# A change to a kernel

A Trainium2 kernel in Tile. Each change is traced through the code before it is run; then its result is given, and at the end why.

## The inputs

From the reference program:

~~~python
D_MODEL = 2048
BATCH = 1
SEQ = 256
DEPTH = 1
HEAD_DIM = 128
N_HEADS = D_MODEL // HEAD_DIM
N_KV_HEADS = 4
ROPE_DIM = HEAD_DIM // 4
ROPE_THETA = 500000.0
N_IDX_HEADS = 16
IDX_DIM = 64
IDX_ROPE_DIM = IDX_DIM // 4
TOPK_MAX = 256
Q_BLOCK = 128
D_RNN = (4 * D_MODEL // 3) // 256 * 256
LRU_BLOCKS = 16
LRU_BLOCK = D_RNN // LRU_BLOCKS
CONV_WIDTH = 4
LRU_C = 8.0
D_FF = (8 * D_MODEL // 3 + 255) // 256 * 256
LN_EPS = 1e-5
DN_ALPHA = (2.0 * DEPTH) ** 0.25
DN_BETA = (8.0 * DEPTH) ** -0.25
IN_WIDTHS = (N_HEADS * HEAD_DIM, N_KV_HEADS * HEAD_DIM, N_KV_HEADS * HEAD_DIM,
             N_IDX_HEADS * IDX_DIM, IDX_DIM, N_IDX_HEADS, D_RNN, D_RNN, 2 * D_MODEL)
IN_TOTAL = sum(IN_WIDTHS)
kernel_name = "hybrid_dsa_rglru_macaron_deepnorm"
_drawn_inputs = setup_inputs
def setup_inputs(seed: int = 0) -> dict:
    key = jax.random.key(seed)
    ks = jax.random.split(key, 24)
    f32 = jnp.float32
    L = DEPTH
    def nrm(k, shape, fan_in, mult=1.0):
        return jax.random.normal(k, shape, f32) * (fan_in ** -0.5) * mult
    def gain(k):
        return 1.0 + 0.02 * jax.random.normal(k, (L, D_MODEL), f32)
    def bias(k, n):
        return 0.02 * jax.random.normal(k, (L, n), f32)
    u = jax.random.uniform(ks[13], (L, D_RNN), f32, minval=0.9, maxval=0.999)
    s = u ** (1.0 / LRU_C)
    lru_lambda = jnp.log(s) - jnp.log1p(-s)
    return {
        "x": jax.random.normal(ks[0], (BATCH, SEQ, D_MODEL), f32),
        "positions": jnp.tile(jnp.arange(SEQ, dtype=jnp.int32)[None, :], (BATCH, 1)),
        "ffn1_w_in": nrm(ks[1], (L, D_MODEL, 2 * D_FF), D_MODEL),
        "ffn1_w_out": nrm(ks[2], (L, D_FF, D_MODEL), D_FF, DN_BETA),
        "ln1_g": gain(ks[3]),
        "ln1_b": bias(ks[4], D_MODEL),
        "w_in": nrm(ks[5], (L, D_MODEL, IN_TOTAL), D_MODEL),
        "conv_w": nrm(ks[6], (L, CONV_WIDTH, D_RNN), CONV_WIDTH),
        "conv_b": bias(ks[7], D_RNN),
        "lru_wa": nrm(ks[8], (L, LRU_BLOCKS, LRU_BLOCK, LRU_BLOCK), LRU_BLOCK),
        "lru_ba": bias(ks[9], D_RNN),
        "lru_wx": nrm(ks[10], (L, LRU_BLOCKS, LRU_BLOCK, LRU_BLOCK), LRU_BLOCK),
        "lru_bx": bias(ks[11], D_RNN),
        "lru_lambda": lru_lambda,
        "w_attn_branch": nrm(ks[12], (L, N_HEADS * HEAD_DIM, D_MODEL), N_HEADS * HEAD_DIM),
        "w_rnn_branch": nrm(ks[14], (L, D_RNN, D_MODEL), D_RNN),
        "w_out": nrm(ks[15], (L, D_MODEL, D_MODEL), D_MODEL, DN_BETA),
        "ln2_g": gain(ks[16]),
        "ln2_b": bias(ks[17], D_MODEL),
        "ffn2_w_in": nrm(ks[18], (L, D_MODEL, 2 * D_FF), D_MODEL),
        "ffn2_w_out": nrm(ks[19], (L, D_FF, D_MODEL), D_FF, DN_BETA),
        "ln3_g": gain(ks[20]),
        "ln3_b": bias(ks[21], D_MODEL),
    }
def setup_inputs(seed=0):
    import zlib
    import numpy as np
    out = dict(_drawn_inputs(seed))
    spreads = {}
    factors = {'ln1_g': 2.724,
     'conv_b': 4.052,
     'lru_ba': 45.345,
     'lru_bx': 34.224,
     'ln2_g': 2.877,
     'ln2_b': 2.797,
     'ln3_g': 8.268,
     'ln3_b': 7.957}
    for name, (base, spread) in spreads.items():
        noise = np.random.default_rng([zlib.crc32(name.encode()), seed]).standard_normal(out[name].shape)
        drawn = base * np.exp(spread * noise) if base else spread * noise
        out[name] = __import__('jax').numpy.asarray(drawn.astype(out[name].dtype))
    for name, factor in factors.items():
        out[name] = (out[name] * factor).astype(out[name].dtype)
    return out
~~~

## The kernel

This version passes the check below. Parts that the changes do not touch are left out, as marked.

~~~python
from collections import deque
from contextlib import ExitStack, nullcontext
import concourse.bass as bass
import concourse.tile as tile
from concourse import mybir
from concourse._compat import with_exitstack
F32 = mybir.dt.float32
F32R = mybir.dt.float32r
I32 = mybir.dt.int32
AF = mybir.ActivationFunctionType
OP = mybir.AluOpType
AX = mybir.AxisListType.X
P = 128
S = 256
D = 2048
FF = 5632
NK = D // P
NKF = FF // P
NBK = NKF // 2
SEGS = ((0, 2), (2, 6), (6, 10), (10, 14), (14, 18), (18, 22))
NH = 16
NKV = 4
NIH = 16
RNN = 2560
NR = RNN // P
EPS = 1e-5
ALPHA = 2.0 ** 0.25
THETA = 500000.0
TOPK = 64
NEG = -1e30
TAKEN = -3e38
ATT_SCALE = 128.0 ** -0.5
WI_SCALE = 16.0 ** -0.5 * 64.0 ** -0.5
LRU_C = 8.0
GRP = 4
TPG = NR // GRP
COLS = {}
# ... lines 38 to 42 left out
NCOLS = _n
LAG = 2
U_BUFS = 53
Z_BUFS = 1
T_BUFS = 8
RAW_BUFS = 5
RAWF_BUFS = 3
WS_BUFS = 1
HL_BUFS = 5
AHEAD = 4
LOADS = 6
FORMS = ("p1q3", "p2", "q5p7", "q4p6")
PIECE = 1024
THREE = (1, 2, 3)
BANKS = {"c": (0, 1), "p1q3": (2, 0), "p2": (0,), "q5p7": (3,), "q4p6": (1, 2)}
FAST_A = (2, 3)
ONE_A = (3,)
def block_plan(chunks, fills, lead=2, n=4, late=True):
    plain = [("c", k) for q in range(n) if q not in chunks for k in (4 * q, 4 * q + 2)]
    forms = [(f, q) for q in chunks for f in FORMS]
    rest = ["o"] * fills
# ... lines 64 to 66 left out
    while plain or rest:
        for which in (plain, rest) if late else (rest, plain):
            if which:
                p = which.pop(0)
                slow.append((p, 0) if p == "o" else p)
    if not forms:
        return plan + slow
    step = len(forms) / (len(slow) + 1)
    n = 0
    for i, f in enumerate(forms):
        plan.append(f)
        while len(slow) > n and i + 1 >= (n + 1) * step:
            plan.append(slow[n])
            n += 1
    return plan
def layer_plans(third=(1, 3)):
    plans = [block_plan((), 0)] * 2
    plans += [block_plan(third, 2, 0)] + [block_plan(THREE if n == 4 else (1, 3), 2, 0) for n in (3, 4, 5)]
    plans += [block_plan(THREE, 4, 3)] * (NBK - 6)
    return plans
FILLS = [(g, nb, 2 * p) for g, (b0, b1) in enumerate(SEGS[:-1]) for nb in range(4) for p in range(b1 - b0)]
PLANS = layer_plans()
PLANS2 = layer_plans()
A_ORDER = (6, 7, None, 4, 5, 0, 1, 2, 3)
A_FAST = {b: () if b == 6 else ONE_A if b in (5, 1) else FAST_A for b in range(8)}
GATE_FAST = ((), (), (), (3,), FAST_A, FAST_A, (), ())
YA_FAST = ((), (0, 1), (0, 1), (0, 1))
YR_FAST = ((0, 1), (0, 1), (0,), (0,))
MG_FAST = ((), (0, 1), (0,))
YA_FORMS = (0, 1)
YR_FORMS = (0, 1)
MG_FORMS = (0, 1)
LAG_MG = (7, 3)
assert all(sum(f == "o" for p in q for f, _ in p) == len(FILLS) for q in (PLANS, PLANS2))
OUT_LAST = ([(nb, k) for nb in (0, 1) for k in (0, 2, 4)] + [(nb, 6) for nb in (0, 1)]
            + [(nb, k) for nb in (2, 3) for k in (0, 2, 4, 6)])
LAG_T = (7, 6)
LAG_LN = 4
WIDE = (4, 3, 2)
WARM = 10
LAG_ROPE = 5
def pairs(w):
    return w.rearrange("p (h q) -> p q h", h=2)
class Weights:
    def __init__(self, nc, pool, pieces, on_piece):
# ... lines 112 to 115 left out
        self.pieces = pieces
        self.raw = {}
        self.sums = {}
        self.hl = {}
        self.loaded = 0
        self.split = 0
        self.cur = -1
        self.limit = None
        self.off = 0
    def key(self, i):
        ap, form = self.pieces[i]
        return id(ap) if form else i
    def size(self, i):
        ap, form = self.pieces[i]
        return ap.shape[1] if not form else 512 if form == "p2" else PIECE
    def load_to(self, i, between=None):
        nc = self.nc
        while self.loaded <= min(i, len(self.pieces) - 1):
            ap, form = self.pieces[self.loaded]
            k = self.key(self.loaded)
            if k not in self.raw:
                n = ap.shape[1]
                if form:
                    t = self.fast_pool.tile([P, 2 * PIECE], F32, name=f"rf{self.loaded}", tag="rf", bufs=RAWF_BUFS)
                else:
                    t = self.pool.tile([P, PIECE], F32, name=f"raw{self.loaded}", tag="raw", bufs=RAW_BUFS)
                self.raw[k] = t
                if between:
                    between(self.loaded)
# ... lines 145 to 150 left out
    def prefetch(self, n):
        nc = self.nc
        done = self.loaded
        for i in range(self.loaded, len(self.pieces)):
            ap, form = self.pieces[i]
            if form and self.key(i) not in self.raw:
                self.loaded, n = i, n - 1
                self.load_to(i)
                if not n:
                    break
        self.loaded = done
    def operand(self, k, form):
        v = self.nc.vector
        b = self.raw[k].rearrange("p (r j c) -> p j r c", r=4, j=4)
        if form == "p1q3":
            t = self.fast_pool.tile([P, PIECE], F32, name=f"ws{self.split}", tag="ws", bufs=WS_BUFS)
            t = self.sums[k] = t.rearrange("p (f r c) -> p f r c", f=2, r=4)
            v.tensor_tensor(t, b[:, 0:4:3], b[:, 1:2].to_broadcast([P, 2, 4, P]), op=OP.add)
            return b[:, 0:4:3]
        t = self.sums[k]
        if form == "p2":
            v.tensor_tensor(b[:, 1], t[:, 1], b[:, 0], op=OP.add)
            return b[:, 2:3]
        if form == "q5p7":
            v.tensor_tensor(b[:, 0], b[:, 1], b[:, 2], op=OP.add)
            return t
        del self.sums[k]
        return b[:, 0:2]
    def split_to(self, i, step=PIECE):
        nc = self.nc
        while self.split <= min(i, len(self.pieces) - 1):
            form = self.pieces[self.split][1]
            self.load_to(self.split)
            k = self.key(self.split)
            if self.split in self.wides:
                h, l = ([self.wide() for _ in range(2)] for _ in range(2))
                for c in range(2):
                    src = self.raw[k][:, c * 512:(c + 1) * 512]
                    nc.scalar.activation(h[c], src, AF.Copy)
                    nc.vector.tensor_tensor(l[c], src, h[c], op=OP.subtract)
                self.hl[self.split] = (h, l)
                del self.raw[k]
                self.split += 1
                continue
            h, l = (self.pool.tile([P, PIECE], F32R, name=f"w{s}{self.split}", tag=f"w{s}", bufs=HL_BUFS)
                    for s in "hl")
            n = self.size(self.split)
            if form:
                parts = [(self.operand(k, form), *(x[:, :n].rearrange("p (f r c) -> p f r c", r=4, c=P)
                                                   for x in (h, l)))]
            else:
                parts = [tuple(x[:, q:min(n, q + step)] for x in (self.raw[k], h, l)) for q in range(0, n, step)]
            for src, hp, lp in parts:
                self.last_h = nc.scalar.activation(hp, src, AF.Copy)
                self.last = nc.vector.tensor_tensor(lp, src, hp, op=OP.subtract)
            self.hl[self.split] = (h, l)
            if form in (None, FORMS[-1]):
                del self.raw[k]
            self.split += 1
    def unit(self, n):
        if self.cur < 0 or self.off == self.size(self.cur):
            self.hl.pop(self.cur, None)
            self.cur += 1
            self.off = 0
            self.load_to(self.cur + AHEAD + LOADS)
            self.split_to(self.limit or self.cur + AHEAD)
            self.on_piece()
        h, l = self.hl[self.cur]
        o = self.off
        self.off += n
        assert self.off <= self.size(self.cur)
        if self.cur in self.wides:
            return pairs(h[o // 512]), pairs(l[o // 512])
        if n == P:
            return h[:, o:o + n], l[:, o:o + n]
        if n == 512:
            return pairs(h[:, o:o + n]), pairs(l[:, o:o + n])
        f, r = divmod(o // S, 2)
        return tuple(v[:, f * 512:(f + 1) * 512].rearrange("p (h r c) -> p r c h", h=2, r=2)[:, r] for v in (h, l))
class Background:
    def __init__(self):
        self.lanes = {}
    def add(self, lane, gen, width=1):
        self.lanes.setdefault(lane, [deque(), [], width])[0].append(gen)
    def step(self):
        for lane in list(self.lanes):
            queue, active, width = self.lanes[lane]
            for g in list(active):
                if next(g, StopIteration) is StopIteration:
                    active.remove(g)
            if len(active) < width and queue:
                g = queue.popleft()
                if next(g, StopIteration) is not StopIteration:
                    active.append(g)
    def busy(self, lane):
        return lane in self.lanes and bool(self.lanes[lane][0] or self.lanes[lane][1])
    def drain(self, *lanes):
        while any(self.busy(l) for l in lanes):
            self.step()
class Lazy:
    def __init__(self, n, per, make, ahead=1, early=0):
        self.n, self.per, self.make, self.ahead, self.early = n, per, make, ahead, early
        self.tiles = []
        self.made = 0
        self.halves = None
    def __len__(self):
        return self.n
    def __getitem__(self, k):
        while self.made < min(self.n // self.per, (k + self.early) // self.per + 1 + self.ahead):
            self.tiles += self.make(self.made)
            self.made += 1
        return self.tiles[k]
@with_exitstack
def tile_layer(ctx, tc, x_fm, x_tm, pos, f1a, f1o, wA, wki, wB, wG, lru, wab, wrb, wo, f2a, f2o,
               cols_d, ln1_g, ln1_b, ln2_g, ln2_b, ln3_g, ln3_b, out):
    nc = tc.nc
    pool = ctx.enter_context(tc.tile_pool(name="sb", bufs=1))
    spill = ctx.enter_context(tc.tile_pool(name="dr", bufs=1, space=bass.MemoryType.DRAM))
    psum = ctx.enter_context(tc.tile_pool(name="ps", bufs=1, space=bass.MemoryType.PSUM))
    ctx.enter_context(tc.manual_schedule(engines={mybir.EngineType.PE, mybir.EngineType.SP, mybir.EngineType.Pool}))
    V, A, T, G = nc.vector, nc.scalar, nc.tensor, nc.gpsimd
    count = [0]
    def name(s):
        count[0] += 1
        return f"{s}{count[0]}"
    def U(s="u", dt=F32):
        return pool.tile([P, 512], dt, name=name(s), tag="u", bufs=U_BUFS)
    def UHL(s):
        return U(s, F32R).rearrange("p (a t) -> p a t", a=2)
    def T1(s="t"):
        return temps.tile([P, S], F32, name=name(s), tag="t", bufs=T_BUFS)
    def SM(n, s="s", dt=F32):
        return pool.tile([P, 32], dt, name=name(s), tag="sm", bufs=21)[:, :n]
    def C(shape, s, dt=F32):
        return pool.tile(shape, dt, name=s)
    def MM():
        return psum.tile([P, 512], F32, name=name("mm"), tag="mm", bufs=4)
    def BP():
        return psum.tile([P, 512], F32, name=name("bp"), tag="bp", bufs=4)
    bg = Background()
    pieces = []
    def plain(aps):
        for ap in aps:
            for o in range(0, ap.shape[1], PIECE):
                pieces.append((ap[:, o:min(ap.shape[1], o + PIECE)], None))
    def block_pieces(ap, plan, fills=None, fo=None):
        chunk = {}
        for f, k in plan:
# ... lines 299 to 304 left out
            else:
                if k not in chunk:
                    chunk[k] = ap[:, k * 2048:(k + 1) * 2048]
                pieces.append((chunk[k], f))
    def ffn_pieces(fa, fo, plans):
        fills = iter(FILLS)
        for n, plan in enumerate(plans):
            block_pieces(fa[n], plan, fills, fo)
        for nb, k in OUT_LAST:
            k += 2 * SEGS[-1][0]
            plain([fo[nb][:, k * 512:k * 512 + PIECE]])
    wides = set()
    def wide(n):
        wides.update(range(len(pieces) - n, len(pieces)))
    ffn_pieces(f1a, f1o, PLANS)
    wide(WIDE[0])
    for i, b in enumerate(A_ORDER):
        if b is None:
            plain([wki])
# ... lines 324 to 327 left out
    RX, RG = 0, NR
# ... lines 329 to 350 left out
    W = Weights(nc, pool, pieces, bg.step)
    W.wide = lambda: U("wd", F32R)
    W.wides = wides
    W.fast_pool = ctx.enter_context(tc.tile_pool(name="f1", bufs=1))
    temps = ctx.enter_context(tc.tile_pool(name="t", bufs=1))
    xraw = [U("x") for _ in range(NK // 2)]
    def warm_up():
        raw, t = U("wu"), U("wu", F32R)
        V.memset(raw, 1.0)
        V.tensor_copy(t, raw)
        for _ in range(WARM):
            ps = BP()
            T.matmul(ps, t[:, :P], t, start=True, stop=True)
    warm_up()
    def load_x_fm(k2):
        nc.sync.dma_start(xraw[k2], x_fm[:, k2 * 512:(k2 + 1) * 512])
    def split_x(k2):
        r = []
        for c in range(2):
            src = xraw[k2][:, c * S:(c + 1) * S]
            hl = UHL("xs")
            A.activation(hl[:, 0], src, AF.Copy)
            V.tensor_tensor(hl[:, 1], src, hl[:, 0], op=OP.subtract)
            r.append(hl)
        return r
# ... lines 376 to 391 left out
    def col(k, i):
        o, w = COLS[k]
        return cols[:, o + i:o + i + 1]
# ... lines 395 to 402 left out
    def first_consts():
        V.tensor_scalar(ident, jp, 0.0, None, op0=OP.is_equal)
        yield
    def consts():
        V.tensor_scalar(tri, jp, 0.0, NEG, op0=OP.is_gt, op1=OP.mult)
# ... lines 408 to 414 left out
        for dst, turn, shift in ((sn, 0.0, 0.0), (cs, 0.25, 1.5707963267948966)):
# ... lines 416 to 418 left out
            V.tensor_scalar(k, k, 12582912.0, None, op0=OP.add)
            V.tensor_scalar(k, k, 12582912.0, None, op0=OP.subtract)
            V.scalar_tensor_tensor(r, k, -6.28125, ang, op0=OP.mult, op1=OP.add)
            V.scalar_tensor_tensor(r, k, -0.0019350051879882812, r, op0=OP.mult, op1=OP.add)
# ... lines 423 to 428 left out
    def recurrent_consts():
# ... lines 430 to 435 left out
        y = SM(NR)
        ya = SM(NR)
        n = SM(NR)
        yield
        V.tensor_scalar(y, lam, -1.0, 0.0, op0=OP.mult, op1=OP.max)
        V.tensor_scalar(n, lam, -1.0, None, op0=OP.mult)
        V.tensor_tensor(ya, lam, n, op=OP.max)
        yield
        V.tensor_scalar(ya, ya, 86.0, None, op0=OP.min)
        V.tensor_scalar(n, ya, 1.4426950408889634, 12582912.0, op0=OP.mult, op1=OP.add)
        V.tensor_scalar(n, n, 12582912.0, None, op0=OP.subtract)
        yield
        r = SM(NR)
        V.scalar_tensor_tensor(r, n, 0.693359375, ya, op0=OP.mult, op1=OP.subtract)
        V.scalar_tensor_tensor(r, n, -0.00021219444005469057, r, op0=OP.mult, op1=OP.add)
        e = SM(NR)
# ... lines 452 to 461 left out
        V.tensor_tensor(e, e, bi.bitcast(F32), op=OP.mult)
# ... lines 463 to 465 left out
        V.tensor_scalar(z, e, 2.0, None, op0=OP.add)
        V.reciprocal(z, z)
        V.tensor_tensor(z, z, e, op=OP.mult)
        yield
        V.tensor_tensor(z2, z, z, op=OP.mult)
# ... lines 471 to 477 left out
        V.tensor_tensor(q, q, z, op=OP.mult)
        V.scalar_tensor_tensor(q, q, 2.0, y, op0=OP.mult, op1=OP.add)
# ... lines 480 to 488 left out
    def later(gen, ins):
        while True:
            with tc.issue_after(ins):
                if next(gen, StopIteration) is StopIteration:
                    return
            yield
    def left(src, forms, k):
        s = U("sf")
        a = [v.rearrange("p (t c) -> p t c", t=2) for v in src]
        q = s.rearrange("p (f c) -> p f c", f=4)
        V.tensor_tensor(q[:, 0], a[0][:, 1], a[1][:, 1], op=OP.subtract)
        V.tensor_tensor(q[:, 2], a[0][:, 0], a[0][:, 1], op=OP.subtract)
        V.tensor_tensor(q[:, 1], q[:, 0], a[0][:, 0], op=OP.subtract)
        V.tensor_tensor(q[:, 3], a[1][:, 0], q[:, 1], op=OP.add)
        h, l = U("sh", F32R), U("sl", F32R)
        A.activation(h, s, AF.Copy)
        V.tensor_tensor(l, s, h, op=OP.subtract)
        forms[k] = h, l
    def left_x(forms):
        for q in THREE:
            for k in (2 * q, 2 * q + 1):
                left((xraw[k][:, :S], xraw[k][:, S:]), forms, k)
                yield
    def left_later(src, forms, k):
        yield
        left(src, forms, k)
    def left_again(x, forms, chunks, lag=0):
        for _ in range(lag):
            yield
        for k in (2 * q + r for q in chunks for r in range(2)):
            f = [T1(), T1()]
            for c in range(2):
                V.tensor_tensor(f[c], x[2 * k + c][:, 0], x[2 * k + c][:, 1], op=OP.add)
            if not lag:
                yield
            left(f, forms, k)
            yield
    xf = {}
    bg.add("main", later(first_consts(), W.last.ins))
    bg.add("main", later(left_x(xf), W.last.ins))
    bg.add("main", later(consts(), W.last.ins))
    Y = [[None] * 4 for _ in range(2)]
    def load_x():
        for _ in range(4):
            yield
        for nb in range(4):
            for t in range(2):
                Y[t][nb] = U("y")
                nc.sync.dma_start(Y[t][nb], x_tm[t * P:(t + 1) * P, nb * 512:(nb + 1) * 512])
            yield
        for nb in range(4):
            for t in range(2):
                A.activation(Y[t][nb], Y[t][nb], AF.Copy, scale=ALPHA)
                yield
    bg.add("y", load_x())
    def row(v, nb, s):
        t = U(s)
        G.dma_start(t, bass.AP(tensor=v.tensor, offset=v.offset + nb * 512, ap=[[0, P], [1, 512]]))
        return t
    def residual(g, b, away=None):
        for nb in range(4):
# ... lines 550 to 555 left out
            for t in range(2):
# ... lines 557 to 560 left out
                yield
    def mmB(ps, x, w, first, last):
        T.matmul(ps, w[0], x.rearrange("p a t -> p (a t)"), start=first, stop=False)
        T.matmul(ps[:, :S], w[1], x[:, 0], start=False, stop=last)
    def blockB(x):
        ps = BP()
        for k in range(len(x)):
            mmB(ps, x[k], W.unit(P), k == 0, k == len(x) - 1)
        return ps
    def three(ps, xh, xl, w, start, stop):
        ps = ps.rearrange("p (q h) -> p q h", h=2)
        T.matmul(ps, xh, w[0], start=start, stop=False)
        T.matmul(ps, xh, w[1], start=False, stop=False)
        T.matmul(ps, xl, w[0], start=False, stop=stop)
    def halves_of(x, t):
        return x[:, 0, t * P:(t + 1) * P], x[:, 1, t * P:(t + 1) * P]
    def tokens(ps, x, t, w, start, stop):
        three(ps, *halves_of(x, t), w, start, stop)
    def together(ops):
        ops = [(ps.rearrange("p (q h) -> p q h", h=2), *rest) for ps, *rest in ops]
        for ps, xh, xl, w, start, stop in ops:
            T.matmul(ps, xh, w[0], start=start, stop=False)
            T.matmul(ps, xl, w[0], start=False, stop=False)
        for ps, xh, xl, w, start, stop in ops:
            T.matmul(ps, xh, w[1], start=False, stop=stop)
# ... lines 586 to 602 left out
        first, last = {}, {}
# ... lines 604 to 612 left out
        for i, (form, k) in enumerate(plan):
# ... lines 614 to 630 left out
            def xop(i, t):
                return [tuple(x[4 * k + 2 * r + i][:, a, t * P:(t + 1) * P] for a in range(2)) for r in range(2)]
            def sop(i):
                return [tuple(v[:, i * P:(i + 1) * P] for v in fs[r]) for r in range(2)]
            def run(ps, ops, start, stop):
                return [(ps, *ops[r], W.unit(S), start and r == 0, stop and r == 1) for r in range(2)]
# ... lines 637 to 646 left out
        ps = [MM(), MM()]
        n = len(x)
        def half(t, k, w):
            tokens(ps[t], x[k], t, w, k == 0, k == n - 1)
# ... lines 651 to 670 left out
    def sumB(ps):
        t = T1()
        A.activation(t, ps[:, S:], AF.Copy)
        s = T1()
        V.tensor_tensor(s, ps[:, :S], t, op=OP.add)
        return s
    def split(dst, f):
        A.activation(dst[:, 0], f, AF.Copy)
        V.tensor_tensor(dst[:, 1], f, dst[:, 0], op=OP.subtract)
    stats = {}
    def new_stats(widths=(24, 24)):
        stats["st"] = [SM(30, "st")[:, :n] for n in widths]
    def y_add(ps, nb, t):
        y = Y[t][nb]
        V.scalar_tensor_tensor(y, ps[t], 0.5, y, op0=OP.mult, op1=OP.add)
        V.bn_stats(stats["st"][t][:, nb * 6:nb * 6 + 6], y)
    class Norm:
        last = False
# ... lines 689 to 701 left out
    class InnerNorm(Norm):
        def __init__(self, gk, bk, fast, after):
            self.gk, self.bk, self.fast, self.after = gk, bk, fast, after
            self.hs = Lazy(NK, 4, self.block, 1, 2)
            self.forms = {}
            self.hs.halves = self
        def half(self, t):
            with tc.high_priority():
                self.emit(t)
        def emit(self, t):
            if t == 0:
                self.first = [UHL("hs") for _ in range(8)]
                self.f = [[U("f") for _ in range(2)] if nb in self.fast else None
                          for nb in range(2)]
            for nb in range(2):
# ... lines 717 to 720 left out
                for j in range(4):
                    k = nb * 4 + j
                    fs = self.f[nb]
                    f = fs[j // 2][:, j % 2 * S + t * P:j % 2 * S + (t + 1) * P] if fs else T1()[:, :P]
                    h, l = (self.first[k][:, i, t * P:(t + 1) * P] for i in range(2))
                    src = ps[:, j * P:(j + 1) * P]
                    self.scaled(f, src, k, t == 1 and j % 2)
                    A.activation(h, f, AF.Copy)
                    V.tensor_tensor(l, f, h, op=OP.subtract)
                if t == 1 and self.f[nb]:
                    for c2, f in enumerate(self.f[nb]):
                        bg.add("left", left_later((f[:, :S], f[:, S:]), self.forms, 2 * nb + c2))
            if t == 1:
                self.hs.tiles = self.first
                self.hs.made = 2
        def norm(self, nb, t):
            y = Y[t][nb]
            V.tensor_scalar(y, y, self.mv[t], self.r[t], op0=OP.subtract, op1=OP.mult)
        def scaled(self, f, src, k, by_v):
            if by_v:
                V.tensor_scalar(f, src, col(self.gk, k), col(self.bk, k), op0=OP.mult, op1=OP.add)
            else:
                A.activation(f, src, AF.Identity, scale=col(self.gk, k), bias=col(self.bk, k))
        def out(self, k, hl, f, src):
            self.scaled(f, src, k, k % 2)
            split(hl, f)
        def block(self, nb):
            for t in range(2):
                self.norm(nb, t)
            hs = []
            for c2 in range(2):
# ... lines 752 to 758 left out
                for c in range(2):
                    hl = UHL("hs")
                    f = fs[:, c * S:(c + 1) * S] if fast else T1()
                    with tc.high_priority():
# ... lines 763 to 769 left out
    class OuterNorm(Norm):
        last = True
        def __init__(self, g, b):
            self.g, self.b, self.rows = g, b, []
        def load(self):
            for v in (self.g, self.b):
                t = W.fast_pool.tile([P, D], F32, name=name("row"), tag="rf", bufs=RAWF_BUFS)
                G.tensor_copy(t[:, :1], stats["st"][1][:, 6:7])
                for o in range(0, D, PIECE):
                    G.dma_start(t[:, o:o + PIECE], bass.AP(tensor=v.tensor, offset=v.offset + o, ap=[[0, P], [1, PIECE]]))
                self.rows.append([t[:, nb * 512:(nb + 1) * 512] for nb in range(4)])
            A.activation(SM(1), stats["st"][1][:, 6:7], AF.Sqrt)
        def finish(self):
# ... lines 783 to 785 left out
            for nb, o, w in ((0, 0, 512), (1, 0, S), (1, S, S)):
                ps = sums[nb, o] = BP()[:, :w]
                T.matmul(ps, ident, self.rows[1][nb][:, o:o + w], start=True, stop=False)
            def first(t, nb):
                y = Y[t][nb]
                V.scalar_tensor_tensor(y, y, self.mv[t], self.rows[0][nb], op0=OP.subtract, op1=OP.mult)
            def second(t, nb, o=0, w=512):
                y = Y[t][nb][:, o:o + w]
                V.scalar_tensor_tensor(y, y, self.r[t], self.rows[1][nb][:, o:o + w], op0=OP.mult, op1=OP.add)
                leave(t, nb, o, w)
            def leave(t, nb, o=0, w=512):
                nc.sync.dma_start(out[t * P:(t + 1) * P, nb * 512 + o:nb * 512 + o + w], Y[t][nb][:, o:o + w])
            for nb in range(4):
                first(0, nb)
            for nb in range(4):
                second(0, nb)
            diag = U("dg")[:, :P]
            A.activation(diag, ident, AF.Copy, scale=self.r[1])
            def by_pe(nb, o=0, w=512):
                ps, y = sums[nb, o], Y[1][nb][:, o:o + w]
                T.matmul(ps, diag, y, start=False, stop=True)
                A.activation(y, ps, AF.Copy)
            first(1, 0)
            first(1, 2)
            by_pe(0)
            second(1, 2)
            leave(1, 0)
            first(1, 1)
            by_pe(1, 0, S)
            by_pe(1, S, S)
            first(1, 3)
            second(1, 3, 0, S)
            second(1, 3, S, S)
            leave(1, 1)
    def last_blocks(x, done):
        n = len(x)
        def stats_of(*a):
            with tc.high_priority():
                done(*a)
        c = MM(), MM()
        late = {2: [], 3: []}
        for k in range(n):
            w = W.unit(512)
            tokens(c[0], x[k], 0, w, k == 0, k == n - 1)
            if k < 2:
                tokens(c[1], x[k], 1, w, k == 0, False)
            else:
                late[2].append(w)
# ... lines 834 to 839 left out
        for k in range(2, n):
            tokens(c[1], x[k], 1, late[2][k - 2], False, k == n - 1)
        stats_of(2, c, 1)
        for h in range(2):
# ... lines 844 to 847 left out
            with tc.high_priority():
                V.scalar_tensor_tensor(y, d[1 + h][:, :S], 0.5, y, op0=OP.mult, op1=OP.add)
                V.bn_stats(stats["st"][1][:, 18 + 6 * h:24 + 6 * h], y)
    def out_product(x, ln, forms=None, pair=False):
        def done(nb, ps, t):
            y_add(ps, nb, t)
            if nb == 3:
                ln.chain(t)
        def end(ps, t):
            with tc.high_priority():
                done(3, ps, t)
        if not pair:
            ready = ()
        else:
            ready = [[MM(), MM()] for _ in range(2)]
            for nb, k0 in OUT_LAST[:8]:
                together([(ready[nb][t], *halves_of(x[k], t), w, k == 0, k == len(x) - 1)
                          for k, w in ((k, W.unit(512)) for k in (k0, k0 + 1)) for t in range(2)])
                if k0 == 6:
                    for t in range(2):
                        done(nb, ready[nb], t)
                    if nb == 1 and ln.last:
                        ln.load()
                    elif nb == 1:
                        W.prefetch(2)
        if ln.last:
            last_blocks(x, done)
            ln.finish()
            return
        for nb in range(len(ready), 4):
# ... lines 878 to 880 left out
            else:
                ps, e = blockF(x, forms, block_plan(MG_FAST[nb] if forms is not None else (), 0, 0, len(x) // 4), None)
                if e:
                    ps = joined(ps, e)
                for t in range(2):
                    done(nb, ps, t)
    def ffn(x, forms, ln, plans):
        def gate(c, e, g, i, lag, plain):
            z = W.fast_pool.tile([P, 4 * S], F32, name=name("z"), tag="z", bufs=Z_BUFS)
            z4 = z.rearrange("p (j c) -> p j c", j=4)
            a, b = z4[:, 0:4:2], z4[:, 1:4:2]
            if e:
                p1, p6, p7, q5 = e[0][:, :S], e[0][:, S:], e[1][:, :S], e[1][:, S:]
                A.activation(z4[:, 0], p1, AF.Copy)
                V.tensor_tensor(z4[:, 1], z4[:, 0], p6, op=OP.add)
                V.tensor_tensor(z4[:, 2], z4[:, 1], p7, op=OP.add)
                V.tensor_tensor(b, q5[:, None, :].to_broadcast([P, 2, S]), z4[:, 1:3], op=OP.subtract)
                for t in range(2):
                    w = 512 if plain or t == 0 else S
# ... lines 900 to 902 left out
            else:
                for t in range(2):
                    A.activation(z4[:, 2 * t], c[t][:, :S], AF.Silu)
                    A.activation(z4[:, 2 * t + 1], c[t][:, S:], AF.Copy)
            V.tensor_tensor(a, a, b, op=OP.mult)
            for _ in range(lag):
# ... lines 909 to 913 left out
            for k in range(2):
                hl = UHL("g")
                with tc.high_priority() if g is first else nullcontext():
                    split(hl, ps[:, k * S:(k + 1) * S])
                g[i + k] = hl
        g = [[None] * (2 * (b1 - b0)) for b0, b1 in SEGS]
        first = g[0]
        fills = iter(FILLS)
        open_ps = []
        def fill():
            s, nb, k0 = next(fills)
            if k0 == 0:
                open_ps[:] = MM(), MM()
            together([(open_ps[t], *halves_of(g[s][k], t), w, k == 0, k == len(g[s]) - 1)
                      for k, w in ((k, W.unit(512)) for k in (k0, k0 + 1)) for t in range(2)])
            if k0 + 2 == len(g[s]):
                for t in range(2):
                    u = W.fast_pool.tile([P, 512], F32, name=name("yd"), tag="yd", bufs=2)
                    A.activation(u, open_ps[t], AF.Copy, scale=0.5)
                    G.dma_start(Y[t][nb], u, accum_op=OP.add)
        for s, (b0, b1) in enumerate(SEGS):
            for n in range(b0, b1):
                if 2 < n < 6:
# ... lines 937 to 941 left out
                bg.add("gate", task)
        new_stats((24, 30) if ln.last else (24, 24))
        out_product(g[-1], ln, pair=True)
    away = [[spill.tile([P, 512], F32, name=name("ys")) for _ in range(4)] for _ in range(2)]
    def put_away():
        for nb in range(4):
            for t in range(2):
                yield
                G.dma_start(away[t][nb], Y[t][nb])
# ... lines 951 to 957 left out
    def rope(vw, half, c, s):
        nh = vw.shape[1]
        n = nh * half
        tmp = T1("rp")
# ... lines 962 to 964 left out
        sb = s[:, None, :].to_broadcast([P, nh, half])
        V.tensor_tensor(a, t1, cb, op=OP.mult)
        V.tensor_tensor(b, t2, sb, op=OP.mult)
        V.tensor_tensor(d, t2, cb, op=OP.mult)
        V.tensor_tensor(e, t1, sb, op=OP.mult)
        V.tensor_tensor(t1, a, b, op=OP.subtract)
        V.tensor_tensor(t2, d, e, op=OP.add)
    def idx_tab(tab, t):
        return tab[:, t].rearrange("p (a b) -> p a b", b=2)[:, :, 0]
    def heads_T(stg, dst, d0, half):
        for t in range(2):
            vw = stg[t].rearrange("p (h d) -> p h d", d=P if half == 16 else 64)
            if half == 16:
                rope(vw, 16, cs[:, t], sn[:, t])
            else:
                rope(vw, 8, idx_tab(cs, t), idx_tab(sn, t))
            yield
        for _ in range(LAG_ROPE):
            yield
        for c2 in range(2):
            ps = BP()
            for c in range(2):
                for t in range(2):
                    T.transpose(ps[:, c * S + t * P:c * S + (t + 1) * P],
                                stg[t][:, (2 * c2 + c) * P:(2 * c2 + c + 1) * P], ident)
            yield
            u = U("hT")
            A.activation(u, ps, AF.Copy)
            dst[d0 + c2] = u
        yield
    def stage(ps):
        r = []
        for t in range(2):
            u = U("stg")
            A.activation(u, ps[t], AF.Copy)
            r.append(u)
        return r
    def joined(c, e):
        s = [U("stg") for _ in range(2)]
        p1, p6, p7, q5 = e[0][:, :S], e[0][:, S:], e[1][:, :S], e[1][:, S:]
        A.activation(s[0][:, :S], p1, AF.Copy)
        V.tensor_tensor(s[0][:, S:], s[0][:, :S], p6, op=OP.add)
        V.tensor_tensor(s[1][:, :S], s[0][:, S:], p7, op=OP.add)
        V.tensor_tensor(s[0][:, S:], q5, s[0][:, S:], op=OP.subtract)
        V.tensor_tensor(s[1][:, S:], q5, s[1][:, :S], op=OP.subtract)
        for t in range(2):
            V.tensor_tensor(s[t], s[t], c[t], op=OP.add)
        return s
    def ki_task(s):
        ps = BP()
        for t in range(2):
            T.transpose(ps[:, t * P:(t + 1) * P], s[:, t * P:(t + 1) * P], ident)
        yield
        k2 = T1("k2")
        for t in range(2):
            A.activation(k2[:, t * P:t * P + 64], ps[:, t * P:t * P + 64], AF.Copy)
            V.tensor_scalar(wi[:, t], ps[:, t * P + 64:t * P + 80], WI_SCALE, None, op0=OP.mult)
        for t in range(2):
            rope(k2[:, t * P:t * P + 64].rearrange("p (h d) -> p h d", h=1), 8, idx_tab(cs, t), idx_tab(sn, t))
            V.tensor_copy(k2[:, t * P + 64:(t + 1) * P], k2[:, t * P:t * P + 64])
        for _ in range(LAG_ROPE):
            yield
        ps = BP()
        for t in range(2):
            T.transpose(ps[:, t * P:(t + 1) * P], k2[:, t * P:(t + 1) * P], ident)
        yield
        A.activation(kiT, ps[:, :S], AF.Copy)
    def indexer(t):
        nk = (t + 1) * P
        sc = bias[:, t * P:t * P + nk]
        for u in range(4):
            pss = [BP(), BP()]
            for i in range(2):
                for c in range(2):
                    T.matmul(pss[i][:, c * S:c * S + nk],
                             qiT[u][64 * i:64 * i + 64, c * S + t * P:c * S + (t + 1) * P],
                             kiT[64 * i:64 * i + 64, :nk], start=True, stop=True)
            yield
            rls = []
            for i in range(2):
                rl = U("rl")
                if nk == S:
                    A.activation(rl, pss[i], AF.Relu)
                else:
                    for c in range(2):
                        A.activation(rl[:, c * S:c * S + nk], pss[i][:, c * S:c * S + nk], AF.Relu)
                rls.append(rl)
            yield
            for h in range(4 * u, 4 * u + 4):
                w = wi[:, t, h:h + 1]
                src = rls[h % 2][:, (h // 2 % 2) * S:(h // 2 % 2) * S + nk]
                if h == 0:
                    V.tensor_scalar(sc, src, w, None, op0=OP.mult)
                else:
                    V.scalar_tensor_tensor(sc, src, w, sc, op0=OP.mult, op1=OP.add)
        yield
        V.tensor_tensor(sc[:, t * P:], sc[:, t * P:], tri, op=OP.add)
        m8 = SM(8)
        for i in range(TOPK // 8):
            V.max(m8, sc)
            V.match_replace(sc, m8, sc, TAKEN)
            if i % 2:
                yield
        bt = bias[:, t * P:t * P + nk]
        V.tensor_scalar(bt, sc, TAKEN, NEG, op0=OP.not_equal, op1=OP.mult)
        V.tensor_tensor(bt[:, t * P:], bt[:, t * P:], tri, op=OP.add)
        done.add(t)
    ya = [None] * NH
    done = set()
    def head(h):
        g = h // (NH // NKV)
        while len(done) < 2 or kT[1] is None or v[1] is None or qT[h // 2] is None:
            yield
        q = qT[h // 2][:, (h % 2) * S:(h % 2 + 1) * S]
        k = kT[g // 2][:, (g % 2) * S:(g % 2 + 1) * S]
        ps = BP()
        T.matmul(ps[:, :P], q[:, :P], k[:, :P], start=True, stop=True)
        T.matmul(ps[:, P:3 * P], q[:, P:], k, start=True, stop=True)
        yield
        s = U("s")[:, :3 * P]
        nm = SM(2)
        sm = SM(2)
        part = (s[:, :P], s[:, P:])
        for t in range(2):
            a, b = t * P, (1 + 2 * t) * P
            V.tensor_tensor_reduce(s[:, a:b], ps[:, a:b], bias[:, a:b], -ATT_SCALE, -2 * NEG, OP.add, OP.min,
                                   nm[:, t:t + 1])
        yield
        for t in range(2):
            A.activation(part[t], part[t], AF.Exp, scale=-1.0, bias=nm[:, t:t + 1], accum_out=sm[:, t:t + 1])
        yield
        V.reciprocal(sm, sm)
        for t in range(2):
            V.tensor_scalar(part[t], part[t], sm[:, t:t + 1], None, op0=OP.mult)
        yield
        ps = BP()
        for c in range(3):
            T.transpose(ps[:, c * P:(c + 1) * P], s[:, c * P:(c + 1) * P], ident)
        yield
        pT = U("pT")[:, :3 * P]
        A.activation(pT, ps[:, :3 * P], AF.Copy)
        yield
        ps = BP()
        T.matmul(ps[:, :S], v[0][:, g * P:(g + 1) * P], pT[:, :S], start=True, stop=False)
        T.matmul(ps[:, P:S], v[1][:, g * P:(g + 1) * P], pT[:, S:], start=False, stop=True)
        yield
        hl = UHL("ya")
        A.activation(hl[:, 0], ps[:, :S], AF.Copy)
        V.tensor_tensor(hl[:, 1], ps[:, :S], hl[:, 0], op=OP.subtract)
        ya[h] = hl
    for i, b in enumerate(A_ORDER):
        if b is None:
            bg.add("rope", ki_task(sumB(blockB(hs))))
            bg.add("rope", indexer(0))
            continue
        stg = stage(blockA(hs)) if i == 0 else joined(*blockF(hs, ln.forms, block_plan(A_FAST[b], 0, 0), None))
        if b >= 6:
            bg.add("rope", heads_T(stg, qiT, (b - 6) * 2, 8))
        elif b == 5:
            v[0], v[1] = stg
        elif b == 4:
            bg.add("qk", heads_T(stg, kT, 0, 16))
        else:
            bg.add("qk", heads_T(stg, qT, 2 * b, 16))
    def token_tiles():
        return [[spill.tile([P, 512], F32, name=name("gd")) for _ in range(2)] for _ in range(4)]
    ga, gr = token_tiles(), token_tiles()
    gate_forms = ln.forms
    ln = None
    def product(x, forms, fast):
        c, e = blockF(x, forms, block_plan(fast, 0, 0, len(x) // 4), None)
        return (joined(c, e), True) if e else (c, False)
    def gate_block(b):
        s, own = product(hs, gate_forms, GATE_FAST[b])
        dst = (ga + gr)[b]
        for t in range(2):
            u = s[t] if own else U("gt")
            A.activation(u, s[t], AF.Tanh, scale=0.5)
            G.dma_start(dst[t], u)
    def fetch(src):
        r = []
        for t in range(2):
            u = U("gf")
            G.dma_start(u, src[t])
            r.append(u)
        return r
    bg.add("rope", indexer(1))
    bg.add("main", later(recurrent_consts(), W.last.ins))
    for h in range(NH):
        bg.add("head", head(h), 4)
    for b in range(6):
        gate_block(b)
    bg.drain("rope", "qk", "head")
    gate_forms, ya_forms = None, {}
    bg.add("left", left_again(ya, ya_forms, YA_FORMS))
    got = fetch(ga[0])
    for nb in range(4):
        g, got = got, fetch(ga[nb + 1]) if nb < 3 else None
        s, _ = product(ya, ya_forms, YA_FAST[nb])
        for t in range(2):
            V.scalar_tensor_tensor(g[t], g[t], 1.0, s[t], op0=OP.add, op1=OP.mult)
            G.dma_start(ga[nb][t], g[t])
    ya = ya_forms = g = s = None
    yr = [None] * NR
    def recur(tiles, last):
        for todo in (tiles[:3], tiles[3:]):
            with tc.issue_after(last.ins):
                for _, xg, vw in todo:
                    A.activation(vw[:, :S], vw[:, :S], AF.Sqrt)
            yield
        for todo in (tiles[:3], tiles[3:]):
            with tc.issue_after(last.ins):
                for i, xg, vw in todo:
                    A.activation(vw[:, S:], vw[:, S:], AF.Exp, scale=sm2[:, i:i + 1], bias=sm2[:, i:i + 1])
            yield
        for i, xg, vw in tiles:
# ... lines 1181 to 1186 left out
            yield
            hl = UHL("yr")
            split(hl, p1)
            yr[i] = hl
            yield
    def halves(v):
        return v.rearrange("p (h q) -> p h q", h=2)
    def mm3(ps, x, w, first, last):
        ps = ps.rearrange("p (q h) -> p q h", h=2)
        xh, xl = pairs(x[:, 0]), pairs(x[:, 1])
        T.matmul(ps, w[0], xh, start=first, stop=False)
        T.matmul(ps, w[0], xl, start=False, stop=False)
        T.matmul(ps, w[1], xh, start=False, stop=last)
    def in_order(ps):
        return ps.rearrange("p (q h) -> p h q", h=2)
    def strips(banks, x):
        ws = W.unit(P), W.unit(P)
        rows = [slice(32 * c, 32 * c + 32) for c in range(GRP)]
        for n, w in enumerate(ws):
            outs = [b[:, n * S:(n + 1) * S].rearrange("p (q h) -> p q h", h=2) for b in banks]
            for i, j in ((0, 0), (0, 1), (1, 0)):
                for r, ps in zip(rows, outs):
                    T.matmul(ps, w[i][r], pairs(x[r, j]), start=n == i == j == 0, stop=False)
    def block3(x):
        ps = MM()[:, :S]
        for k in range(len(x)):
            mm3(ps, x[k], W.unit(P), k == 0, k == len(x) - 1)
        return in_order(ps)
    xgs, xcs, tiles = {}, {}, []
    def gated(i, vw, t):
        last = A.activation(vw[:, :S], vw[:, S:], AF.Tanh, scale=sp2[:, i:i + 1], bias=sp2[:, i:i + 1])
        V.scalar_tensor_tensor(xgs[i][:, :S], t, 1.0, xgs[i][:, :S], op0=OP.add, op1=OP.mult)
        tiles.append((i, xgs[i], vw))
        return last
    for j in range(NR + LAG):
        if j < NR:
# ... lines 1223 to 1225 left out
            A.activation(halves(xc), s, AF.Identity, scale=col("conv_w", 3 * NR + j), bias=col("conv_b", j))
            raw = T1()
            A.activation(halves(raw), s, AF.Copy)
            for tap in (2, 1, 0):
                sh = 3 - tap
                V.scalar_tensor_tensor(xc[:, sh:], raw[:, :S - sh], col("conv_w", tap * NR + j), xc[:, sh:],
                                       op0=OP.mult, op1=OP.add)
            hl = UHL("xc")
            split(hl, xc)
            xgs[j] = xg
            xcs[j] = hl
            A.activation(halves(xg[:, S:]), block3(hs), AF.Gelu_apprx_tanh)
        if j >= LAG:
# ... lines 1239 to 1245 left out
            for n in range(2):
                mm3(ps[:, n * S:(n + 1) * S], xcs[i], W.unit(P), False, n == 1)
            vw, t = U("vw"), T1()
            A.activation(halves(vw[:, S:]), in_order(ps[:, :S]), AF.Tanh, scale=0.5, bias=hba[:, i:i + 1])
            A.activation(halves(t), in_order(ps[:, S:]), AF.Tanh, scale=0.5, bias=hbx[:, i:i + 1])
            gated(i, vw, t)
            if c == TPG - 1:
# ... lines 1253 to 1259 left out
                for n in range(2):
                    a, b = slice(64 * n, 64 * n + 64), slice(64 - 64 * n, 128 - 64 * n)
                    src = ps[:, n * S:(n + 1) * S]
                    A.activation(halves(vw[a, S:]), in_order(src[a]), AF.Tanh, scale=0.5, bias=hba[a, i:i + 1])
                    A.activation(halves(u[a]), in_order(src[b]), AF.Copy)
                A.activation(t, u, AF.Tanh, scale=0.5, bias=hbx[:, i:i + 1])
                last = gated(i, vw, t)
                bg.add("rec", recur(tiles, last))
                tiles = []
    gate_block(6)
# ... lines 1270 to 1276 left out
    def merge(s, nb):
        for _ in range(LAG_MG[nb == 3]):
            yield
        for c2 in range(2):
# ... lines 1281 to 1285 left out
            for c in range(2):
                hl = UHL("mg")
                with tc.high_priority() if nb == 3 else nullcontext():
                    split(hl, ps[:, c * S:(c + 1) * S])
                mg[4 * nb + 2 * c2 + c] = hl
    for nb in range(4):
# ... lines 1292 to 1307 left out
def _layout(x, positions, ffn1_w_in, ffn1_w_out, ln1_g, ln1_b, w_in, conv_w, conv_b, lru_wa, lru_ba,
# ... lines 1309 to 1311 left out
    def c(a):
        return np.ascontiguousarray(a)
    def paired(v, fast):
        n, _, nk, _ = v.shape
        out = np.empty((n, P, nk * 512), v.dtype)
        for b in range(n):
            out[b] = v[b].reshape(P, nk, 256, 2).transpose(0, 1, 3, 2).reshape(P, -1)
            for q in fast[b]:
                u = v[b][:, 4 * q:4 * q + 4].reshape(P, 2, 2, 2, P, 2)
                out[b][:, q * 2048:(q + 1) * 2048] = u.transpose(0, 5, 1, 2, 3, 4).reshape(P, -1)
        return out
    def f_in(w, plans):
        fast = [sorted({k for f, k in plan if f in FORMS}) for plan in plans]
        return paired(w.reshape(NK, P, 2, NBK, 256).transpose(3, 1, 0, 2, 4).reshape(NBK, P, NK, 512), fast)
    def f_out(w):
        return paired(w.reshape(NKF, P, 4, 512).transpose(2, 1, 0, 3), [()] * 4)
    def a_blocks(w, fast):
        n = w.shape[1] // 512
        nk = w.shape[0] // P
        return paired(w.reshape(nk, P, n, 512).transpose(2, 1, 0, 3), fast)
    def b_blocks(w):
        nk, n = w.shape[0] // P, w.shape[1] // P
        v = w.reshape(nk, P, n, P).transpose(2, 0, 1, 3).reshape(nk * n // 16, 16, P, P)
        return c(v.transpose(0, 2, 1, 3)).reshape(nk * n // 16, P, 2048)
# ... lines 1336 to 1340 left out
    def recurrent(wa, wx):
        lr = np.zeros((GRP, P, 16, P), wa.dtype)
        for g in range(GRP):
            for c in range(GRP):
# ... lines 1345 to 1348 left out
                for n, m, col in ((0, a, row), (1, x, x_col)):
                    lr[g, row, n] = m[P:, :P]
                    lr[g, :, 2 * c + 2 + n] = m[:P, :P]
                    lr[g, :, half + c % 2, col] = m[:P, P:]
                    lr[g, row, half + 2, col] = m[P:, P:]
        return lr.reshape(GRP, P, -1)
    def pc(vec, n):
        return vec.reshape(n, P).T
    def pr(vec):
        return pc(vec.reshape(-1)[order], NR)
# ... lines 1359 to 1372 left out
def kernel(**inputs):
# ... lines 1374 to 1376 left out
    arrays = _layout(**{k: np.asarray(v) for k, v in inputs.items()})
    nc = bacc.Bacc("TRN2", target_bir_lowering=False, num_devices=1, dynamic_dma_scratch_size=4096)
    args = [nc.dram_tensor(k, a.shape, mybir.dt.from_np(a.dtype), kind="ExternalInput").ap()
            for k, a in arrays.items()]
    args.append(nc.dram_tensor("out", (S, D), F32, kind="ExternalOutput").ap())
# ... lines 1382 to 1386 left out
~~~

## The check

Each version is built for the chip and then run in the instruction-level simulator with its race detector on. The run must end, and the outputs must be finite and agree with the reference within bounds. A version can fail by a data race, a semaphore race, a deadlock, NaN or inf, wrong values, a read of memory that it has not written, or a refusal by the build. The simulator fills memory that was never written with NaN and refuses most reads of bytes that still belong to an earlier tile. Tile gives a tile its slot at its first write; tiles of one tag take their slots in the order in which the code first writes them, while other ready work may be reordered; a deadlock over slots is found when the kernel is built.

## Change 1, to the kernel above

~~~diff
--- before.py
+++ after.py
@@ -200,6 +200,10 @@
                                                    for x in (h, l)))]
             else:
                 parts = [tuple(x[:, q:min(n, q + step)] for x in (self.raw[k], h, l)) for q in range(0, n, step)]
+            if not form:
+                lr = self.raw[k].bitcast(F32R)
+                parts = [(src, hp, lr[:, q * step:q * step + src.shape[1]]) for q, (src, hp, lp) in enumerate(parts)]
+                l = lr
             for src, hp, lp in parts:
                 self.last_h = nc.scalar.activation(hp, src, AF.Copy)
                 self.last = nc.vector.tensor_tensor(lp, src, hp, op=OP.subtract)
~~~

### Trace

1. The diff has one hunk, inside `split_to`, on the non-wide path with `form` None.
 - `lr = self.raw[k].bitcast(F32R)` views the fp32 `raw` tile (`[P, 1024]`, tag `raw`, 5 slots).
 - `parts` is rebuilt so that the low part goes to `lr[:, q*step : ...]` instead of the `wl` tile.
 - `l = lr` puts the raw view in `self.hl`. The `wl` tile of such a piece is created and never written. No semaphore or bank is named.

2. Are the indices right? For n=1024, step=1024: one part, `lr[:, 0:1024]`. With step 512: q=0 gives 0:512, q=1 gives 512:1024. A short piece uses `src.shape[1]`. Each part lands on the columns it came from, and `unit` reads `l[:, o:o+n]` at those same columns, written by the subtract.

3. Does the in-place write destroy an input too early? ScalarE reads `src` and writes `hp`. VectorE then computes `src - hp` into the same addresses; it needs `hp`, so it follows the activation. Output and input have equal element size and coincide exactly rather than partly overlapping, and both tensor inputs are in SBUF. The value is the old low part, written as F32R. Nothing wrong in value.

4. The unwritten `wl` tile: a slot is taken at first write, so it holds none and nobody reads it. Form pieces still use `wl`.

5. How long does a raw slot now live? Before, the last access to raw i was the subtract of split i. Now `h, l = self.hl[self.cur]` hands the raw view to matmuls, so slot i is free only after the last matmul on piece i. `del self.raw[k]` drops a Python name, not those accesses.

6. Does a plain run stall? Piece 5 needs the slot of piece 0; its matmuls precede piece 5's on PE and need only loads issued earlier. Middle trip: load i+5 waits for matmul i, and matmul i waits on loads up to i. No cycle there. The start-up loads of `xraw` stand in left-out lines and are not used.

7. Are there places where weights outlive the next pieces? `last_blocks` keeps them: `late[2].append(w)` for k >= 2, read by `tokens(c[1], x[k], 1, late[2][k - 2], ...)` afterwards. The last segment is (18, 22), so n = 8 and `OUT_LAST` gives 16 pieces. Number them 0..15: 8..11 are nb=2 and 12..15 are nb=3, each holding two k. Piece 8 is k=0,1 and is fully used at once; pieces 9, 10, 11 stay held.

8. What runs between? Part of `last_blocks` is left out (six lines after the first loop). The printed parts show `late = {2: [], 3: []}` and that `d[1 + h]` is finished after the `late[2]` loop, so the nb=3 weights are kept in `late[3]` in those lines, before the `late[2]` loop. Their `W.unit` calls then lie between the loops.

9. How did the old pools manage? Held `wh` tiles would be 9, 10, 11, 12, 13: five, equal to `HL_BUFS`. Pieces 14 and 15 need another home, and `WIDE = (4, 3, 2)` ends in 2, which fits the last two pieces taking `wd` tiles from tag `u`. The call for that entry is left out, but the count matches exactly.

10. Do wide pieces avoid the raw tag? No. `load_to` takes a `raw` tile for every piece without a form, wide or not; the wide branch only changes `h` and `l`. So load 14 needs a `raw` slot while 9, 10, 11, 12, 13 hold all five through their low parts.

11. Follow the wait. DMA 14 waits for a raw slot. The earliest release is piece 9, after the `late[2]` matmuls. PE is under `manual_schedule`, so those stand behind the matmuls on pieces 14 and 15. These need split 14, which needs DMA 14. The circle is closed: DMA 14 -> late matmul 9 -> matmul 14 -> split 14 -> DMA 14. Previously raw 9 was freed by its own split.

12. Other places: in the first `ffn` and the merge no printed line keeps plain weights past five pieces; `together` takes two units from one piece.

13. Weighing: values and races close in steps 2 to 4. Slot exhaustion at piece 14 does not depend on timing, since PE order is fixed and five tiles are held. The only softness is the left-out middle of `last_blocks`. The forecast is a deadlock over `raw` slots, found as the kernel is built.

Verdict before the run: it deadlocks (chance of passing: 10 in 100).

### Result

The version deadlocked.

~~~text
DeadlockException: Deadlock detected!
Tile raw1156_24800 (needed by I-24801, InstDMACopy from kernel.py::146) is waiting for a slot of tag 'raw' of pool 'sb' (bufs=5); all of that tag's slots are held by raw1151_24695, raw1152_24728, raw1153_24746, raw1154_24764, raw1155_24782.
If the tiles on a line above must be live at the same time, raise bufs= for their tag or give some of them another tag.
  line 1386, in kernel: with tile.TileContext(nc) as tc:
~~~

## Why change 1 failed

Another version passed the same check. Against the failing version (the hunks that bear on the fault; 3 others are left out):

~~~diff
--- before.py
+++ after.py
@@ -200,10 +200,6 @@
                                                    for x in (h, l)))]
             else:
                 parts = [tuple(x[:, q:min(n, q + step)] for x in (self.raw[k], h, l)) for q in range(0, n, step)]
-            if not form:
-                lr = self.raw[k].bitcast(F32R)
-                parts = [(src, hp, lr[:, q * step:q * step + src.shape[1]]) for q, (src, hp, lp) in enumerate(parts)]
-                l = lr
             for src, hp, lp in parts:
                 self.last_h = nc.scalar.activation(hp, src, AF.Copy)
                 self.last = nc.vector.tensor_tensor(lp, src, hp, op=OP.subtract)
~~~

The added `l = lr` puts a view of the raw tile into `self.hl`, so a plain piece keeps its `raw` slot until its last matmul. Before, the subtract in `split_to` was the last access. The message shows tag `raw` (bufs=5) held by raw1151 to raw1155, while the DMA for raw1156 waits.

The place is likely `last_blocks` of the second FFN. The total of pieces depends on left-out lines, so 1156 cannot be placed exactly. There, `late[2].append(w)` keeps three nb=2 pieces (k=2 to 7) for a later loop. If the first two nb=3 pieces are kept likewise, all five slots are taken. The next piece needs a slot even though it is probably wide, because `load_to` picks `raw` for every piece without a form. PE order is fixed by `manual_schedule`. The held weights' matmuls then come after matmuls needing the waiting load, and the circle closes.

The rule: a slot is given at first write and returns only after the last access.

Hunk 1 cures it by removing the alias. Low parts return to `wl` (`HL_BUFS = 5`), and the raw slot is free after the split. The same late loops pass there: `wl` holds five pieces, and the final two can use `wd` tiles of tag `u`.

On a chip. The build stops while the instructions are being ordered, so no program exists and nothing reaches a chip.

The trace in hindsight. The forecast was right. Steps 5 and 11 decided it: the slot now lives until the matmul, and five retained pieces block the sixth load. The message confirms five consecutive holders and the next piece waiting. Steps 8, 9 and 11 rested partly on left-out lines: that nb=3 weights are kept before the `late[2]` loop, that the last two pieces are wide, and that matmuls on 14 and 15 precede the late loop. The message fits all three but prints no position within the tail, so numbering the holders 9 to 13 stays likely. Step 13's doubt about the missing middle is settled as to the outcome.

To carry over. When a change reuses a staging tile as a kept operand, recount that tag's slots over the new lifetime, especially where a tail loop retains several operands while still loading more under a fixed engine order.
